# A change to a kernel

A Trainium2 kernel in Tile. Each change is traced through the code before it is run; then its result is given, and at the end why.

## The inputs

From the reference program:

~~~python
D_MODEL = 1024
BATCH = 1
SEQ = 2048
DEPTH = 1
D_INNER = D_MODEL
HEAD_DIM = 64
N_HEADS = D_INNER // HEAD_DIM
N_MIXERS = 2
GRID_W = 64
NA_ROWS = 8
NA_COLS = 16
NA_QBLOCK = 16
NA_KBLOCK = NA_QBLOCK + NA_COLS
DIL_PAIRS = ((128, 1), (512, 4), (2048, 16))
N_DIL_GROUPS = len(DIL_PAIRS)
RMS_EPS = 1e-6
NEG_INF = -1e30
kernel_name = "hybrid_natten_dilated_encoder"
_drawn_inputs = setup_inputs
def setup_inputs(seed: int = 0) -> dict:
    key = jax.random.key(seed)
    ks = jax.random.split(key, 10)
    f32 = jnp.float32
    n_in_a = 4 * D_INNER
    n_in_b = (3 * N_DIL_GROUPS + 1) * D_INNER
    return {
        "x": jax.random.normal(ks[0], (BATCH, SEQ, D_MODEL), f32),
        "norm_0": 1.0 + 0.02 * jax.random.normal(ks[1], (D_MODEL,), f32),
        "w_in_0": jax.random.normal(ks[2], (D_MODEL, n_in_a), f32) * D_MODEL ** -0.5,
        "rpb_0": 0.02 * jax.random.normal(ks[3], (N_HEADS, 2 * NA_ROWS - 1, 2 * NA_COLS - 1), f32),
        "w_out_0": jax.random.normal(ks[4], (D_INNER, D_MODEL), f32) * D_INNER ** -0.5,
        "norm_1": 1.0 + 0.02 * jax.random.normal(ks[5], (D_MODEL,), f32),
        "w_in_1": jax.random.normal(ks[6], (D_MODEL, n_in_b), f32) * D_MODEL ** -0.5,
        "w_out_1": jax.random.normal(ks[7], (D_INNER, D_MODEL), f32) * D_INNER ** -0.5,
        "norm_f": 1.0 + 0.02 * jax.random.normal(ks[8], (D_MODEL,), f32),
    }
def setup_inputs(seed=0):
    import zlib
    import numpy as np
    out = dict(_drawn_inputs(seed))
    spreads = {}
    factors = {'norm_0': 8.0, 'rpb_0': 24.106, 'norm_f': 8.985}
    for name, (base, spread) in spreads.items():
        noise = np.random.default_rng([zlib.crc32(name.encode()), seed]).standard_normal(out[name].shape)
        drawn = base * np.exp(spread * noise) if base else spread * noise
        out[name] = __import__('jax').numpy.asarray(drawn.astype(out[name].dtype))
    for name, factor in factors.items():
        out[name] = (out[name] * factor).astype(out[name].dtype)
    return out
~~~

## The kernel

This version passes the check below. Parts that the changes do not touch are left out, as marked.

~~~python
from contextlib import ExitStack
import numpy as np
import concourse.bass as bass
import concourse.tile as tile
from concourse import mybir
from concourse._compat import with_exitstack
from concourse.masks import make_identity
F32 = mybir.dt.float32
F32R = mybir.dt.float32r
BF16 = mybir.dt.bfloat16
I32 = mybir.dt.int32
AF = mybir.ActivationFunctionType
OP = mybir.AluOpType
PSUM = bass.MemoryType.PSUM
DRAM = bass.MemoryType.DRAM
S, D, H, HD = 2048, 1024, 16, 64
ROWS, GW, KH, KW = 32, 64, 8, 16
NK = D // 128
# ... lines 19 to 23 left out
KEY_ROWS = [(0, 11), (4, 19), (12, 27), (20, 32)]
HALF_KEYS = [((0, 8), (0, 11)), ((4, 15), (8, 19)), ((12, 23), (16, 27)), ((20, 31), (24, 32))]
TABLES = [(0, 0, 8), (4, 0, 11), (28, 24, 32)]
HALF_TABLE = [(0, 1), (1, 1), (1, 1), (1, 2)]
TAB_N = [(k1 - k0) * 24 for _, k0, k1 in TABLES]
FOURS = [(0, 1, 6, 7), (2, 3, 4, 5)]
EDGE = 8
KINDS = {"q": 0, "k": 4, "v": 8, "g": 12}
# ... lines 32 to 48 left out
def build(ctx, tc, x, xr, xt, wg, tab, w_out, n0, nf, out):
    nc = tc.nc
    ctx.enter_context(tc.manual_schedule())
    dram = ctx.enter_context(tc.tile_pool(name="dram", bufs=1, space=DRAM))
    qd = [dram.tile([128, S], F32, name=f"qd{p}") for p in range(NP)]
    kd = [dram.tile([128, S], F32, name=f"kd{p}") for p in range(NP)]
    sgd = [dram.tile([128, S], F32, name=f"sgd{p}") for p in range(NP)]
    vd = [dram.tile([4, S, 128], F32, name=f"vd{u}") for u in range(2)]
    ogd = [dram.tile([128, 4, NP, 128], F32, name=f"ogd{T}") for T in range(4)]
    wod = {f: dram.tile([128, 4, 2, 512], F32, name=f"wod{f}") for f in ("T1", "T2", "T3", "T4")}
    def pool(name, bufs):
        p = ctx.enter_context(tc.tile_pool(name=name, bufs=bufs))
        return lambda shape, dt, nm: p.tile(shape, dt, name=nm, tag=name)
    one = ctx.enter_context(tc.tile_pool(name="one", bufs=1))
    xs = pool("xs", 32)
    wp = pool("wp", 8)
    raw = pool("raw", 6)
    kp = pool("kp", 2)
    qp = pool("qp", 2)
    vp = pool("vp", 2)
    vhalf = []
    def vh(shape, dt, nm):
        if not vhalf:
            t = vp([128, 1024], dt, nm)
            vhalf.extend((t[:, :512], t[:, 512:]))
        return vhalf.pop(0)
    sp = pool("sp", 2)
    xp = pool("xp", 8)
    mkp = pool("mkp", 1)
    pt = pool("pt", 1)
    emp = pool("emp", 2)
    ep = pool("ep", 2)
    def sixths():
# ... lines 82 to 87 stand in the diff
    banks = ctx.enter_context(tc.tile_pool(name="banks", bufs=8, space=PSUM))
    def bank(n, name):
        return banks.tile([128, n], F32, name=name, tag="bank")
    z = ev([128, 512], BF16, "z")
    nc.vector.memset(z, 0.0)
    zp = bank(512, "zp")
    for _ in range(8):
        nc.tensor.matmul(zp, z[:, :128], z, start=True, stop=True)
    ident = one.tile([128, 128], F32, name="ident")
    make_identity(nc, ident)
    ones = one.tile([128, 128], F32, name="ones")
    nc.vector.memset(ones, 1.0)
    onesr = one.tile([128, 128], F32R, name="onesr")
    rt = one.tile([128, 16], F32, name="rt")
    rth = one.tile([128, 8], F32, name="rth")
    g0 = one.tile([128, NK], F32, name="g0")
    accs = [one.tile([128, 512], F32, name=f"acc{i}") for i in range(2)]
    nc.scalar.dma_start(g0, n0)
    def rsqrt(y, m, n):
        h = tiny.tile([128, 8], I32, name="h")[:, :n]
        a = tiny.tile([128, 8], F32, name="a")[:, :n]
        nc.vector.tensor_scalar(h, m.bitcast(I32), 1, None, op0=OP.arith_shift_right)
        nc.vector.tensor_scalar(y.bitcast(I32), h, -1, 0x5F3759DF, op0=OP.mult, op1=OP.add)
        for _ in range(3):
            nc.vector.tensor_tensor(a, y, y, OP.mult)
            nc.vector.scalar_tensor_tensor(a, a, -0.5, m, op0=OP.mult, op1=OP.mult)
            nc.vector.scalar_tensor_tensor(y, a, 1.5, y, op0=OP.add, op1=OP.mult)
    hh, hl = {}, {}
    rb = {}
    raws, wh, wl, asked_at = {}, {}, {}, {}
    woh, wol = {}, {}
    def load_item(it):
        kind, a, b = it
        t = raws[it] = raw([128, 512], F32, "raw")
        asked_at[it] = now()
        if kind == "w":
            nc.sync.dma_start(t, wg[a[0], :, 512 * b:512 * b + 512])
        else:
            nc.sync.dma_start(t, w_out[a * 128:(a + 1) * 128, b * 512:(b + 1) * 512])
    def use_item(it):
        kind, a, b = it
        state["event"] = clock[0]
        t = raws.pop(it)
        if kind == "w":
            t = t.rearrange("p (k c) -> p k c", c=256)
            if a[0] == WV[0]:
                wh[b], wl[b] = wp([128, 2, 512], F32R, "wh"), wp([128, 2, 512], F32R, "wl")
            o = (a[0] - WV[0]) * 256
            split_to(wh[b][:, :, o:o + 256], wl[b][:, :, o:o + 256], t, None)
        else:
            h, l = xs([128, 512], F32R, "woh"), xs([128, 512], F32R, "wol")
            woh[a, b], wol[a, b] = h, l
            nc.scalar.activation(h, t, AF.Copy)
            nc.vector.tensor_tensor(l, t, h.bitcast(F32), OP.subtract)
# ... lines 142 to 148 left out
    def stats(c):
        ss = rows.pop(c)
        m = tiny.tile([128, 8], F32, name="m")[:, :4]
        nc.vector.tensor_tensor(m, ss[:, 0:8:2], ss[:, 1:8:2], OP.add)
        nc.vector.tensor_scalar(m, m, 1.0 / D, EPS, op0=OP.mult, op1=OP.add)
        rsqrt(rt[:, 4 * c:4 * c + 4], m, 4)
        if c < 2:
            nc.vector.tensor_scalar(rth[:, 4 * c:4 * c + 4], rt[:, 4 * c:4 * c + 4], 0.5, None, op0=OP.mult)
    dgs = {}
    def diagonal(c):
        dg = ev([128, 512], F32, "dg")
        for i in range(4):
            nc.vector.tensor_scalar(dg[:, i * 128:(i + 1) * 128], ident, rt[:, 4 * c + i:4 * c + i + 1], None,
                                    op0=OP.mult)
        dgs[c] = h, l = ev([128, 512], F32R, "dgh"), ev([128, 512], F32R, "dgl")
        nc.scalar.activation(h, dg, AF.Copy)
        nc.vector.tensor_tensor(l, dg, h.bitcast(F32), OP.subtract)
    def spread_rstd(c):
        p = bank(512, "prb")
        h, l = dgs.pop(c)
        nc.tensor.matmul(p, onesr, h, start=True, stop=False)
        nc.tensor.matmul(p, onesr, l, start=False, stop=True)
        rb[c] = rbp([128, 512], F32, "rb")
        if c < 2:
            nc.scalar.activation(lay("k", rb[c]), of("k", p), AF.Copy)
        else:
            nc.scalar.activation(rb[c], p, AF.Copy)
    def reorder_rstd(c):
        t = rbp([128, 512], F32, "rb")
        nc.scalar.activation(t.rearrange("p (s r c) -> p s r c", r=8, c=8),
                             rb[c].rearrange("p (r s c) -> p s r c", s=8, c=8), AF.Copy)
# ... lines 180 to 182 left out
    WV = KINDS["v"] + 2, 1
    items = [("w", (WV[0] + a, 1), b) for b in range(4) for a in range(2)]
    items += [("o", a, b) for b in range(2) for a in range(NK)]
# ... lines 186 to 193 left out
    def load_ahead():
        while state["loaded"] < min(len(items), state["used"] + AHEAD):
            load_item(items[state["loaded"]])
            state["loaded"] += 1
    def consume(n, asked=False, turn=False):
        for _ in range(n):
# ... lines 200 to 210 left out
        while it in items[state["used"]:]:
# ... lines 212 to 219 left out
    def store(key, lag, f):
        n = len(later)
        while n and later[n - 1][0] > clock[0] + lag:
            n -= 1
        later.insert(n, (clock[0] + lag, key, f))
    def due(n):
        clock[0] += n
        while later and later[0][0] <= clock[0]:
            later.pop(0)[2]()
    written = set()
    def must(*keys):
        assert all(k in written for k in keys), keys
# ... lines 232 to 240 left out
    def give(kind, hp, c, t, bank_=False):
        while sum(e[1][0] in "kqg" for e in later) > 1:
# ... lines 243 to 245 left out
        to, at = (lambda o: lay(kind, o), of(kind, t)) if bank_ else (lambda o: o, t)
# ... lines 247 to 256 left out
    def evac_v(u, t, p):
        v = ev([128, 512], F32, "v")
        nc.scalar.activation(v, p, AF.Copy, scale=rth[:, t:t + 1] if t < 8 else 0.5)
        dst = vd[u].rearrange("h n d -> n h d")[t * 128:t * 128 + 128]
        written.add(("v", u, t))
        store(("v", u, t), 8, lambda: nc.sync.dma_start(dst, v.rearrange("p (h d) -> p h d", h=4)))
    order7 = (1, 6, 2, 7, 5, 4, 3)
    uses = {1: ("A11", "B11"), 2: ("A12", "B21"), 3: ("S4", "B22"), 4: ("A22", "T4"),
            5: ("S1", "T1"), 6: ("S2", "T2"), 7: ("S3", "T3")}
    quarter = {"A11": 0, "A12": 1, "A21": 2, "A22": 3}
    def seven_products(us, c0, X1, also):
        seq = [(n, P) for n in range(len(us)) for P in order7]
        last = len(us) - 1
        A, F, B, U = {}, {}, {}, {}
        made = [0]
# ... lines 272 to 285 left out
        def product(n, P):
# ... lines 287 to 291 left out
            for k in range(4):
                c = slice(k * 128, k * 128 + 128)
                for m in range(3):
                    nc.tensor.matmul(B[n, P], t[:, int(m == 2), c], x[k][int(m == 1)],
                                     start=P in (1, 6, 5) and k == 0 and m == 0, stop=k == 3 and m == 2,
                                     skip_group_check=True)
# ... lines 298 to 302 left out
        def add(n, i, P):
            kind = us[n][0]
            U[n, i] = xp([128, 512], F32, "u")
            nc.vector.tensor_tensor(lay(kind, U[n, i]), of(kind, B[n, P]), lay(kind, U[n, 1]), OP.add)
# ... lines 307 to 313 left out
        def ahead(i, lead=6):
            n, j = divmod(i, 7)
            if j == 5 and n + 2 <= last:
                for f in ("A21", "A22", "A11"):
                    load_w(n + 2, f)
            if j == 0 and n + 1 <= last:
                load_w(n + 1, "A12")
            while made[0] < len(seq) and made[0] <= i + lead:
                form(*seq[made[0]])
                made[0] += 1
            f = {0: "S1", 1: "S2", 2: "S3", 4: "S4"}.get(j)
            if f and n + 1 <= last:
                sum_(n + 1, f)
        def run():
            then = []
            for i, (n, P) in enumerate(seq):
# ... lines 330 to 334 left out
                elif P == 6:
                    add(n, "2", 6)
                elif P == 2:
                    if c0 == 0:
                        evac(kind, 2 * j, c0, B[n, 2], then)
                    else:
                        then.append(lambda kind=kind, j=j, p=B[n, 2]: give(kind, 2 * j, c0, p, True))
                elif P == 7:
                    add(n, "3", 7)
                elif P == 5:
                    out_(n, 1, c0 + 1, 5, U[n, "3"], then)
                elif P == 4:
                    out_(n, 1, c0, 4, U[n, 1], then)
                elif P == 3:
                    out_(n, 0, c0 + 1, 3, U[n, "2"], then)
                for f in now:
                    f()
                ahead(i)
# ... lines 353 to 355 left out
        return ahead, run
    def gain(f, k):
        r = 4 * (int(f[1]) - 1) + k
        return g0[:, r:r + 1]
    def load_x(c0, f, k, to, cols=slice(0, 512)):
        r, c = int(f[1]) - 1, int(f[2]) - 1 + c0
        nc.sync.dma_start(to[:, cols], xt[(4 * r + k) * 128:(4 * r + k + 1) * 128, c * 512 + cols.start:c * 512 + cols.stop])
    def normed(f, c, k, t):
        nc.vector.scalar_tensor_tensor(t, t, gain(f, k), rb[c], op0=OP.mult, op1=OP.mult)
    def split_to(h, l, t, scale):
        if scale is None:
            nc.scalar.activation(h, t, AF.Copy)
            nc.vector.tensor_tensor(l, t, h.bitcast(F32), OP.subtract)
        else:
            nc.scalar.activation(h, t, AF.Copy, scale=scale)
            nc.vector.scalar_tensor_tensor(l, t, scale, h.bitcast(F32), op0=OP.mult, op1=OP.subtract)
    VR, W = {}, {}
    def load_v0(u, a, b, t=None, cols=slice(0, 512), by=nc.sync):
        key = u, a, b
        if key not in VR:
            VR[key] = t or raw([128, 512], F32, "raw")
        o = 512 * b
        by.dma_start(VR[key][:, cols], wg[KINDS["v"] + 2 * u + a, :, o + cols.start:o + cols.stop])
    def split_v(u, a, b, ks=(0, 1), by=None, fresh=True):
        t = VR[u, a, b].rearrange("p (k c) -> p k c", c=256)
        if ks[0] == 0 and (a == 0 if by is None else a == 1) and fresh:
            W[u, b] = wp([128, 2, 512], F32R, "wh"), wp([128, 2, 512], F32R, "wl")
        s, k = slice(a * 256, a * 256 + 256), slice(ks[0], ks[-1] + 1)
        h, l = W[u, b][0][:, k, s], W[u, b][1][:, k, s]
        if by is None:
            nc.scalar.activation(h, t[:, k], AF.Copy)
        else:
            by.tensor_copy(h, t[:, k])
        nc.vector.tensor_tensor(l, t[:, k], h.bitcast(F32), OP.subtract)
        if (a, ks[-1]) == (1, 1):
            for a in range(2):
                del VR[u, a, b]
    ps = {}
    def values_of(X1, u, ts, ks):
        for t in ts:
            if ks[0] == 0:
                ps[t] = bank(512, "pv")
        for k in ks:
            x = X1["B%d%d" % (k // 4 + 1, ts[0] // 4 % 2 + 1)][k % 4]
            h, l = W[u, k // 2][0][:, k % 2], W[u, k // 2][1][:, k % 2]
            for m, (a, b) in enumerate(((x[0], h), (x[0], l), (x[1], h))):
                for t in ts:
                    o = slice(t % 4 * 128, t % 4 * 128 + 128)
                    nc.tensor.matmul(ps[t], a[:, o], b, start=k == 0 and m == 0, stop=k == NK - 1 and m == 2)
                    due(1)
    def fours(p, n, dt):
        t = p([128, n * 512], dt, "four")
        return [t[:, i * 512:i * 512 + 512] for i in range(n)]
    def places_of(slots):
        for a in slots:
            yield from fours(*a, F32R) if isinstance(a, tuple) else [a]
    RW = {}
    def weights_ahead(k, i):
        b = RW.setdefault(k, {})
        if i == 0:
            t = mkp([128, 3, 512], F32, "raww")
            b.update(zip(("B11", "B12", "B21", "B22"), [t[:, j] for j in range(3)] + [lp([128, 512], F32, "raww")]))
            for f, t in b.items():
                r, c = int(f[1]) - 1, int(f[2]) - 1
                nc.sync.dma_start(t, w_out[(4 * r + k) * 128:(4 * r + k + 1) * 128, c * 512:c * 512 + 512])
        if 3 <= i <= 6:
            to, x_, y_, o = (("B22", "B22", "B12", OP.subtract), ("B12", "B12", "B11", OP.subtract),
                             ("B11", "B11", "B22", OP.add), ("B21", "B21", "B11", OP.subtract))[i - 3]
            nc.vector.tensor_tensor(b[to], b[x_], b[y_], o)
        if 7 <= i <= 10:
            f, t = (("T2", b["B11"]), ("T3", b["B22"]), ("T1", b["B12"]), ("T4", b["B21"]))[i - 7]
            h, l = ev([128, 512], F32R, "wh"), t.bitcast(F32R)
            split_to(h, l, t, None)
            for m, v in enumerate((h, l)):
                written.add(("wo", k, f, m))
                store(("wo", k, f, m), 6, lambda m=m, v=v: nc.sync.dma_start(wod[f][:, k, m], v.bitcast(F32)))
    X2 = {}
    L2 = {}
# ... lines 434 to 441 stand in the diff
        land["x12"] += fours(kp, 2, F32)
# ... lines 443 to 449 stand in the diff
            if f == "T1":
                X1.setdefault(f, []).append((xs([128, 512], F32R, "h"), xs([128, 512], F32R, "l")))
            elif f[0] == "T":
                X1.setdefault(f, []).append((next(slots), next(slots)))
            split_to(*X1[f][k], t, scale and gain(scale, k))
        rows_in = {}
        def load_rows(*hs):
            for t, j in hs:
                rows_in[t, j] = row_at.pop(0)
                nc.sync.dma_start(rows_in[t, j], xr[t * 128:t * 128 + 128, 512 * j:512 * j + 512])
        def square_rows(*hs):
            for t, j in hs:
                row_at.append(rows_in.pop((t, j)))
                square(t, j, row_at[-1])
        def also(n, i):
            m = n + len(us) - 1
            if (m, i) == (4, 0):
                reorder_rstd(0)
                reorder_rstd(1)
            if m < 8 and i == 2:
                more_rows[m] = xp([128, 512], F32, "row"), xp([128, 512], F32, "row")
                for j in range(2):
                    nc.sync.dma_start(more_rows[m][j], xr[(8 + m) * 128:(9 + m) * 128, 512 * j:512 * j + 512])
            if m < 8 and i == 6:
                for j, t in enumerate(more_rows.pop(m)):
                    square(8 + m, j, t)
                if m in (3, 7):
                    stats(2 + m // 4)
            if (n, i) == (-3, 1):
                diagonal(2)
            if (n, i) == (-3, 3):
                spread_rstd(2)
            if (n, i) == (-3, 5):
                spot2 = mkp([128, 3, 512], F32, "spot")
                L2["x11"] = [spot2[:, k] for k in range(3)] + [lp([128, 512], F32, "land")]
                for k in range(4):
                    load_x(2, "x11", k, L2["x11"][k])
            if (n, i) == (-2, 2):
                L2["x21"] = [xp([128, 512], F32, "land") for _ in range(4)]
                for k in range(4):
                    load_x(2, "x21", k, L2["x21"][k])
# ... lines 491 to 493 left out
            if (n, i) == (-3, 4):
                diagonal(3)
            if n == 0:
                if i == 0:
                    for a, b in ((0, 0), (1, 0), (0, 1)):
                        load_v0(0, a, b)
                    X2["B11"] = [(xs([128, 512], F32R, "h"), xs([128, 512], F32R, "l")) for _ in range(4)]
                    for k in (0, 1):
                        split_to(*X2["B11"][k], L2["x11"][k], None)
                elif i == 1:
                    for a, b in ((1, 1), (0, 2), (1, 2)):
                        load_v0(0, a, b)
                    for k in (2, 3):
                        split_to(*X2["B11"][k], L2["x11"][k], None)
                    split_v(0, 0, 0)
                    split_v(0, 1, 0)
                elif i == 2:
                    X2["B21"] = [(xs([128, 512], F32R, "h"), xs([128, 512], F32R, "l")) for _ in range(4)]
                    split_v(0, 0, 1)
                elif i == 3:
                    split_v(0, 1, 1)
                    L2["x12"] = [vh([128, 512], F32, "land") for _ in range(4)]
                    for k in range(4):
                        load_x(2, "x12", k, L2["x12"][k])
                    for a in range(2):
                        load_v0(0, a, 3)
                elif i in (4, 5):
                    for k in (0, 1) if i == 4 else (2, 3):
                        split_to(*X2["B21"][k], L2["x21"][k], None)
                    if i == 5:
                        split_v(0, 0, 2)
                        split_v(0, 1, 2)
        norms = {(-2, 3): ("x11", 0), (-2, 5): ("x11", 1), (-1, 0): ("x11", 2), (-1, 1): ("x11", 3),
                 (-1, 3): ("x21", 0), (-1, 4): ("x21", 1), (-1, 5): ("x21", 2), (-1, 6): ("x21", 3)}
        ahead, run = seven_products(us, 0, X1, also)
        parts_ = slice(0, 256), slice(256, 512)
        load_v0(0, 0, 0, cols=parts_[0], by=nc.scalar)
        load_x(0, "x11", 0, land["x11"][0], parts_[0])
        nc.scalar.activation(onesr, ones, AF.Copy)
        load_v0(0, 1, 0, cols=parts_[0])
        load_x(0, "x11", 0, land["x11"][0], parts_[1])
        load_v0(0, 0, 0, cols=parts_[1])
        load_v0(0, 1, 0, cols=parts_[1])
        load("x11", 1)
        for b in (1, 2, 3):
            for j in range(2):
                for a in range(2):
# ... lines 541 to 646 stand in the diff
        x22 = [xp([128, 512], F32, "land") for _ in range(4)]
        sixth = sixths()
        for k in range(4):
            load_x(2, "x22", k, x22[k])
        slots = {"T2": places_of([(emp, 4)] + [(kp, 2)] * 2),
                 "T3": places_of([(sp, 1)] * 2 + sixth),
                 "T4": places_of([(vh, 1)] * 4 + [(emp, 4)])}
        def also(n, i):
            if then:
                then.pop(0)()
            if -10 <= n < -2:
                weights_ahead(*divmod(7 * (n + 10) + i, 14))
            if (n, i) == (-1, 5):
                again = mkp([128, 3, 512], F32, "again")
                L2["x12"] = [again[:, k] for k in range(3)] + [lp([128, 512], F32, "again")]
                for k in range(4):
                    load_x(2, "x12", k, L2["x12"][k])
            if n == 0:
                if i == 0:
                    load_ahead()
                    for f in (load_tab(0, 0), load_k(0, 0), load_q(0, 0)):
                        f()
                    for k in range(4):
                        normed("x12", 3, k, L2["x12"][k])
                if i in (1, 2, 3):
                    consume(1)
                if i == 4:
                    consume(1)
                    X2["B12"] = [(xs([128, 512], F32R, "h"), xs([128, 512], F32R, "l")) for _ in range(4)]
                if i in (4, 5):
                    for k in (0, 1) if i == 4 else (2, 3):
                        split_to(*X2["B12"][k], L2["x12"][k], None)
                if i in (5, 6):
                    consume(2)
        ahead, run = seven_products(units_two, 2, X2, also)
        def pair(u, ts, *do):
            for b in range(4):
                values_of(X2, u, ts, (2 * b, 2 * b + 1))
                if b < len(do):
                    do[b]()
        def both(*fs):
            return lambda: [f() for f in fs]
        def block(f, x, *ks):
            def g():
                if f not in X2:
                    X2[f] = [(xs([128, 512], F32R, "h"), xs([128, 512], F32R, "l")) for _ in range(4)]
                for k in ks:
                    normed(f, 3, k, x[k])
                    split_to(*X2[f][k], x[k], None)
            return g
        def w(u, b):
            return lambda: [split_v(u, a, b) for a in range(2)]
        def lw(u, *bs):
            return lambda: [load_v0(u, a, b) for b in bs for a in range(2)]
        def v(u, *ts):
            return lambda: [evac_v(u, t, ps[t]) for t in ts]
        def t123(*ks):
            def g():
                for k in ks:
                    a, b, c = x11[k], x12[k], x22[k]
                    e = nc.gpsimd if k == 3 else nc.vector
                    e.tensor_tensor(c, c, b, OP.subtract)
                    e.tensor_tensor(b, b, a, OP.subtract)
                    e.tensor_tensor(a, a, c, OP.add)
            return g
        def t4(*ks):
            def g():
                for k in ks:
                    nc.gpsimd.tensor_tensor(x21[k], x21[k], x11[k], OP.subtract)
            return g
        def form(f, x, *ks):
            def g():
                for k in ks:
                    h, l = next(slots[f]), next(slots[f])
                    X2.setdefault(f, []).append((h, l))
                    split_to(h, l, x[k], None)
            return g
        def t1(*ks):
            def g():
                for k in ks:
                    split_to(*X2["B12"][k], x12[k], None)
                X2["T1"] = X2["B12"]
            return g
        pair(0, (8, 9), both(w(0, 3), lambda: spread_rstd(3)), block("B12", x12, 0, 1), block("B12", x12, 2, 3),
             block("B22", x22, 0, 1))
        pair(0, (10, 11), both(v(0, 8, 9), block("B22", x22, 2, 3)), both(t123(0), t123(3)), t123(1), t123(2))
        pair(0, (12, 13), v(0, 10, 11), form("T3", x22, 0, 1), both(form("T3", x22, 2, 3), lambda: ahead(-9, -1)),
             form("T2", x11, 0, 1))
        pair(0, (14, 15), both(v(0, 12, 13), form("T2", x11, 2, 3), lambda: ahead(-8, -1)), lambda: ahead(-7, -1),
             both(lambda: ahead(-6, -1), lambda: ahead(-5), t1(0, 1)), both(lambda: ahead(-4), lambda: ahead(-3), lambda: ahead(-2)))
        ahead(-1)
        then = [both(v(0, 14, 15), t1(2, 3)), both(t4(0, 1, 2, 3), form("T4", x21, 0)), form("T4", x21, 1, 2), form("T4", x21, 3)]
        run()
        for k in range(NK):
            for c in (2, 3):
                hh[k, c], hl[k, c] = X2["B%d%d" % (k // 4 + 1, c - 1)][k % 4]
    def values_left():
        for t in range(8, 16):
            c, o = t // 4, slice(t % 4 * 128, t % 4 * 128 + 128)
            p = bank(512, "pv")
# ... lines 747 to 750 left out
            for k in range(NK):
# ... lines 752 to 757 left out
                h, l = wh[k // 2][:, k % 2], wl[k // 2][:, k % 2]
                for m, (x_, w_) in enumerate(((hh[k, c], h), (hh[k, c], l), (hl[k, c], h))):
# ... lines 760 to 764 left out
    KT, VT, QT, EM, SG = {}, {}, {}, {}, {}
# ... lines 766 to 770 left out
    def slot(T, p):
        return 7 if p == lastp[T] else p - (p > lastp[T])
# ... lines 773 to 801 left out
    def load_tab(p, T):
        def table():
            used = sorted(set(HALF_TABLE[T]))
            at = 4 * sum(TAB_N[:used[0]])
# ... lines 806 to 830 left out
    def scores(i, between=None):
# ... lines 832 to 834 left out
        for C in cs:
# ... lines 836 to 839 left out
            for h, b in enumerate(FOURS[C % 2]):
                at = EDGE + (b - 1) * 8 + (k0 - KEY_ROWS[T][0]) * GW
# ... lines 842 to 849 left out
        for j, (C, pst) in enumerate(got):
            X[i, C], XF[i, C] = zip(*[room(T, C, s) for s in range(2)])
            for s in range(2):
                o = 2 * j + s
                ps, em = (v.rearrange("p (s k) -> p s k", s=3) for v in (pst[s], EM[p, T, HALF_TABLE[T][C // 2], C % 2, s]))
# ... lines 855 to 871 left out
    def turns(m):
# ... lines 873 to 875 left out
        to = t.rearrange("p (s j h c q) -> p s j h c q", s=2, j=3, c=4, h=2)
        for j in range(3):
            b = [bank(512, f"ph{h}") for h in range(2)]
            at = [x.rearrange("p (s c q) -> p s c q", s=2, c=4) for x in b]
# ... lines 880 to 929 left out
    tiles = S // 256
# ... lines 931 to 979 left out
    def finish(n):
# ... lines 981 to 986 left out
        def scale():
# ... lines 988 to 1000 left out
    def run_roots():
        while roots and (roots[0][0] <= clock[0] or ended[0]):
            _, n, root, scale, send = roots.pop(0)
# ... lines 1004 to 1030 left out
    def outputs():
# ... lines 1032 to 1035 left out
        def ahead(k, i=0):
            n = ready["loaded"]
            if n < tiles and place[n] <= k + 4 and og_ready(n):
                more_og()
            if ready["res"] < min(squared[0] + RES_BUFS, k + 3, len(turns_)):
                more_rows()
            n = ready["split"]
            ready["turn"] = k
            if ended[0] and n < ready["loaded"] and place[n] <= k + 2 and now() - loaded_at[n] >= 28 and whole(n):
                split_og(n)
                ready["split"] += 1
# ... lines 1047 to 1086 left out
    A, F, B, U, R, STF = {}, {}, {}, {}, {}, {}
# ... lines 1088 to 1125 left out
    def product_o(n, P):
        if P in (1, 6, 5):
# ... lines 1128 to 1131 left out
        for k in range(4):
            c = slice(k * 128, k * 128 + 128)
            for m in range(3):
                nc.tensor.matmul(B[n, P], t[:, int(m == 2), c], WO[uses[P][1], k][int(m == 1)],
                                 start=P in (1, 6, 5) and k == 0 and m == 0, stop=k == 3 and m == 2,
                                 skip_group_check=True)
# ... lines 1138 to 1149 left out
    def finish_o(n, a):
# ... lines 1151 to 1155 left out
        def scale(c):
# ... lines 1157 to 1189 left out
    def evac_o(n, P):
# ... lines 1191 to 1206 left out
        elif P == 7:
# ... lines 1208 to 1211 left out
            waits.pop(n, lambda: None)()
# ... lines 1213 to 1248 left out
    def tail():
# ... lines 1250 to 1256 left out
        def at(t, f, *a):
            store(("tail",), t, lambda: f(*a))
# ... lines 1259 to 1278 left out
        for n, P in order_t:
# ... lines 1280 to 1372 left out
def kernel(**inputs):
# ... lines 1374 to 1376 left out
    xp = x.reshape(4, 8, 8, 8, D).transpose(0, 2, 1, 3, 4).reshape(S, D)
    xc = x.reshape(ROWS, 8, 8, D).transpose(0, 2, 1, 3).reshape(S, D)
    w = np.asarray(inputs["w_in_0"]).reshape(NK, 128, NU, 256).transpose(2, 1, 0, 3)
    wg = np.array([w[u] if KINDS["v"] <= u < KINDS["g"] else w[u].reshape(128, NK, 2, 128).transpose(0, 2, 1, 3).reshape(128, NK, 256)
# ... lines 1381 to 1392 left out
    args = [nc.dram_tensor(f"in_{n}_dram", a.shape, mybir.dt.from_np(a.dtype), kind="ExternalInput").ap()
            for n, a in arrays.items()]
    args.append(nc.dram_tensor("out_0_dram", (S, D), F32, kind="ExternalOutput").ap())
# ... lines 1396 to 1400 left out
~~~

## The check

Each version is built for the chip and then run in the instruction-level simulator with its race detector on. The run must end, and the outputs must be finite and agree with the reference within bounds. A version can fail by a data race, a semaphore race, a deadlock, NaN or inf, wrong values, a read of memory that it has not written, or a refusal by the build. The simulator fills memory that was never written with NaN and refuses most reads of bytes that still belong to an earlier tile. Tile gives a tile its slot at its first write; tiles of one tag take their slots in the order in which the code first writes them, while other ready work may be reordered; a deadlock over slots is found when the kernel is built.

## Change 1, to the kernel above

~~~diff
--- before.py
+++ after.py
@@ -82,6 +82,7 @@
         t = pt([128, 3072], F32R, "sixths")
         return [t[:, i * 512:i * 512 + 512] for i in range(6)]
     lp = pool("lp", 1)
+    more = pool("more", 2)
     ev = pool("ev", 8)
     rbp = pool("rbp", 3)
     tiny = ctx.enter_context(tc.tile_pool(name="tiny", bufs=6))
@@ -434,8 +435,13 @@
     more_rows = {}
     def stage_one():
         us = [("k", j) for j in range(4)] + [(k, j) for j in range(4) for k in "qg"]
+        for u, a, b in ((0, a, b) for b in range(4) for a in range(2)):
+            VR[u, a, b] = xs([128, 512], F32, "raw")
+        for a, b in ((a, b) for b in range(3) for a in range(2)):
+            VR[1, a, b] = raw([128, 512], F32, "raw")
+        VR[1, 0, 3], VR[1, 1, 3] = accs
         X1 = {f: [(xs([128, 512], F32R, "h"), xs([128, 512], F32R, "l")) for _ in range(4)]
-              for f in ("B12", "B11", "B21", "B22")}
+              for f in ("B11", "B21", "B22")}
         spot = mkp([128, 3, 512], F32, "spot")
         land = {f: [p([128, 512], F32, "land") for _ in range(4)] for f, p in (("x22", xp), ("x11", vh))}
         land["x12"] = fours(kp, 2, F32)
@@ -443,7 +449,7 @@
         sixth = sixths()
         land["x21"] = [spot[:, k] for k in range(3)] + [lp([128, 512], F32, "land")]
         row_at = fours(emp, 4, F32) + fours(emp, 4, F32)
-        slots = places_of([(emp, 4)] * 2 + [(sp, 1)] * 2 + sixth[:2] + [(vh, 1)] * 4 + sixth[2:] + [(kp, 2)] * 2)
+        slots = places_of([(sp, 1)] * 2 + sixth + [(emp, 4)] * 2 + [(vh, 1)] * 4 + [(kp, 2)] * 2)
         def load(f, k):
             load_x(0, f, k, land[f][k])
         def split(f, t, k, scale=None):
@@ -541,106 +547,213 @@
                     if b == 1:
                         load_v0(0, a, b, cols=parts_[j])
                     elif j == 0:
-                        load_v0(0, a, b, ev([128, 512], F32, "raw") if b == 3 else None)
+                        load_v0(0, a, b)
                 load("x%d1" % (b // 2 + 1), (2 * b + j) % 4)
+        for b in range(2):
+            for a in range(2):
+                load_v0(1, a, b)
+                load_v0(1, a, b + 2)
+                load("x22", 2 * b + a)
         for k in range(4):
             load("x12", k)
         halves_of = lambda c: [(4 * c + t, j) for t in range(4) for j in range(2)]
-        load_rows(*halves_of(0)[:6])
+        load_rows(*halves_of(0))
+        U = {}
+        blocks = {"A11": (0, 0), "A12": (0, 2), "A21": (1, 0), "A22": (1, 2)}
+        places_v = {"S1": "A22", "S2": "A11", "S3": "A21", "S4": "A12"}
+        WV_ = {}
+        def raw_v(f, a, b):
+            u, o = blocks[f]
+            return VR[u, a, o + b]
+        def sum_v(f, *qs):
+            x, y, o = {"S1": ("A21", "A22", OP.add), "S2": ("A22", "A11", OP.subtract),
+                       "S3": ("A11", "A21", OP.subtract), "S4": ("A12", "A11", OP.subtract)}[f]
+            for a, b in qs:
+                nc.vector.tensor_tensor(raw_v(places_v[f], a, b), raw_v(x, a, b), raw_v(y, a, b), o)
+        def form_v(f, b, as_=(0, 1)):
+            if as_[0] == 0:
+                WV_[f, b] = wp([128, 2, 512], F32R, "wh"), wp([128, 2, 512], F32R, "wl")
+            for a in as_:
+                t = raw_v(places_v.get(f, f), a, b).rearrange("p (k c) -> p k c", c=256)
+                s = slice(a * 256, a * 256 + 256)
+                split_to(WV_[f, b][0][:, :, s], WV_[f, b][1][:, :, s], t, None)
+        bank_of = {1: 1, 2: 1, 3: 3, 6: 6, 7: 6, 4: 6, 5: 5}
+        B = {}
+        plan = []
+        step = [0]
+        def products_v(P, ts, ks):
+            f = uses[P][0]
+            for t in ts:
+                if P == bank_of[P] and ks[0] == 0:
+                    B[P, t] = bank(512, "pv")
+                for k in ks:
+                    x = X1[uses[P][1]][k]
+                    h, l = (w[:, k % 2] for w in WV_[f, k // 2])
+                    for m, (a, b) in enumerate(((x[0], h), (x[0], l), (x[1], h))):
+                        while plan and plan[0][0] <= step[0]:
+                            plan.pop(0)[1]()
+                        nc.tensor.matmul(B[bank_of[P], t], a[:, t * 128:t * 128 + 128], b,
+                                         start=P == bank_of[P] and k == 0 and m == 0, stop=k == 3 and m == 2,
+                                         skip_group_check=True)
+                        due(1)
+                        step[0] += 1
+        def send_v(u, t, v):
+            dst = vd[u].rearrange("h n d -> n h d")[t * 128:t * 128 + 128]
+            written.add(("v", u, t))
+            store(("v", u, t), 8, lambda: nc.sync.dma_start(dst, v.rearrange("p (h d) -> p h d", h=4)))
+        def scaled(u, t, v):
+            nc.scalar.activation(v, v, AF.Copy, scale=rth[:, t:t + 1])
+            send_v(u, t, v)
+        def keep_v(t):
+            U[1, t] = xp([128, 512], F32, "u")
+            nc.scalar.activation(U[1, t], B[1, t], AF.Copy)
+        def add_v(to, P, t, x, made=None):
+            U[to, t] = made or U[x, t]
+            nc.vector.tensor_tensor(U[to, t], B[bank_of[P], t], U[x, t], OP.add)
+        def t3(*ks):
+            for k in ks:
+                nc.vector.scalar_tensor_tensor(land["x22"][k], land["x22"][k], gain("x22", k), T2[k], op0=OP.mult, op1=OP.subtract)
+        def t2(*ks):
+            for k in ks:
+                nc.vector.scalar_tensor_tensor(T2[k], land["x11"][k], gain("x11", k), land["x22"][k], op0=OP.mult, op1=OP.add)
+        def y12(*ks):
+            for k in ks:
+                T2[k] = ev([128, 512], F32, "y")
+                nc.scalar.activation(T2[k], land["x12"][k], AF.Copy, scale=gain("x12", k))
+        def t1(*ks):
+            for k in ks:
+                nc.vector.tensor_tensor(land["x12"][k], land["x12"][k], land["x11"][k], OP.subtract)
+        def t4(*ks):
+            for k in ks:
+                d = land["x21"][k]
+                nc.vector.scalar_tensor_tensor(d, d, gain("x21", k), T2[k], op0=OP.mult, op1=OP.subtract)
+        T2 = {}
+        spare = [ep([128, 512], F32, "u") for _ in range(2)] + [more([128, 512], F32, "u") for _ in range(2)]
+        def cut(f, x, *ks):
+            for k in ks:
+                split(f, T2[k] if f == "T2" else land[x][k], k, x if f[0] == "B" else "x11" if f == "T1" else None)
+        def reload(a, b):
+            VR["A22", a, b] = raw([128, 512], F32, "raw")
+            o = 512 * (b + 2)
+            nc.sync.dma_start(VR["A22", a, b], wg[KINDS["v"] + 2 + a, :, o:o + 512])
+        def form_22(b):
+            WV_["A22", b] = wp([128, 2, 512], F32R, "wh"), wp([128, 2, 512], F32R, "wl")
+            for a in range(2):
+                s = slice(a * 256, a * 256 + 256)
+                split_to(WV_["A22", b][0][:, :, s], WV_["A22", b][1][:, :, s],
+                         VR["A22", a, b].rearrange("p (k c) -> p k c", c=256), None)
+        qs = [(a, b) for b in range(2) for a in range(2)]
+        def at(n, f, *a):
+            plan.append((n, lambda: f(*a)))
+            plan.sort(key=lambda e: e[0])
         for k in range(4):
-            load("x22", k)
-        for k in range(NK):
+            at(14 + 6 * k, cut, "B21", "x21", k)
+        for b in range(2):
+            at(20 + 12 * b, form_v, "A12", b)
+        for t in range(4):
+            at(31 + 6 * t, keep_v, t)
+        for i, q in enumerate(qs):
+            at(50 + 6 * i, sum_v, "S1", q)
+            at(51 + 6 * i, sum_v, "S2", q)
+            at(52 + 6 * i, sum_v, "S4", q)
+            at(53 + 6 * i, cut, "B22", "x22", i)
+        for b in range(2):
+            at(64 + 10 * b, form_v, "S4", b)
+        at(76, square_rows, *halves_of(0)[:4])
+        for k in range(4):
+            at(80 + 4 * k, y12, k)
+            at(82 + 4 * k, t3, k)
+            at(84 + 4 * k, t2, k)
+            at(100 + 4 * k, cut, "T2", None, k)
+        at(96, square_rows, *halves_of(0)[4:])
+        at(97, load_rows, *halves_of(1))
+        at(98, stats, 0)
+        for b in range(2):
+            at(112 + 10 * b, form_v, "S2", b)
+        for t in range(4):
+            at(120 + 3 * t, lambda t=t: evac_v(0, t, B[1, t]))
+        for t in range(4):
+            at(120 + 6 * t + 7, lambda t=t: add_v(3, 3, t, 1, spare[t]))
+        for i, q in enumerate(qs):
+            at(146 + 4 * i, sum_v, "S3", q)
+        for k in range(4):
+            at(150 + 4 * k, cut, "T3", "x22", k)
+        for b in range(2):
+            at(160 + 10 * b, form_v, "S3", b)
+        for i, (a, b) in enumerate(qs):
+            at(184, reload, a, b)
+        for t in range(4):
+            at(144 + 12 * t + 13, add_v, 3, 6, t, 3)
+        at(136, square_rows, *halves_of(1)[:4])
+        at(144, square_rows, *halves_of(1)[4:])
+        for k in range(4):
+            at(180 + 2 * k, t1, k)
+            at(190 + 3 * k, cut, "T1", "x12", k)
+            at(194 + 3 * k, t4, k)
+            at(206 + 4 * k, cut, "T4", "x21", k)
+        at(210, stats, 1)
+        for b in range(2):
+            at(216 + 8 * b, form_22, b)
+        for t in range(4):
+            at(192 + 12 * t + 13, lambda t=t: add_v("3", 7, t, 1, ev([128, 512], F32, "u3")))
+        for b in range(2):
+            at(256 + 8 * b, form_v, "S1", b)
+        for t in range(4):
+            at(240 + 12 * t + 13, add_v, 1, 4, t, 1)
+            at(240 + 12 * t + 17, lambda t=t: scaled(1, t, U[1, t]))
+        at(270, ahead, -9, -1)
+        at(276, ahead, -8, -1)
+        at(282, diagonal, 0)
+        at(288, ahead, -7, -1)
+        at(292, ahead, -6, -1)
+        at(296, lambda: spread_rstd(0))
+        at(297, diagonal, 1)
+        at(301, ahead, -5)
+        at(308, ahead, -4)
+        at(312, lambda: spread_rstd(1))
+        at(316, ahead, -3)
+        at(322, ahead, -2)
+        at(330, ahead, -1)
+        def last_v(t):
+            add_v(3, 5, t, 3)
+            add_v("3", 5, t, "3")
+        for t in range(4):
+            at(288 + 12 * t + 13, last_v, t)
+            at(288 + 12 * t + 18, lambda t=t: [scaled(0, 4 + t, U[3, t]), scaled(1, 4 + t, U["3", t])])
+        for k in range(2):
             if k == 0:
+                WV_["A11", 0] = wp([128, 2, 512], F32R, "wh"), wp([128, 2, 512], F32R, "wl")
                 for h in range(2):
-                    if h == 0:
-                        split_v(0, 1, 0, (0,), nc.vector)
-                    split_to(*(t[:, parts_[h]] for t in X1["B11"][0]), land["x11"][0][:, parts_[h]], gain("x11", 0))
-                    if h == 0:
-                        split_v(0, 0, 0, (0,), fresh=False)
-                    values_of(X1, 0, (2 * h, 2 * h + 1), (0,))
+                    for a in ((1, 0) if h == 0 else ()):
+                        t = raw_v("A11", a, 0).rearrange("p (k c) -> p k c", c=256)
+                        s = slice(a * 256, a * 256 + 256)
+                        hi, lo = (w[:, :1, s] for w in WV_["A11", 0])
+                        if a:
+                            nc.vector.tensor_copy(hi, t[:, :1])
+                        else:
+                            split_to(*(t_[:, parts_[h]] for t_ in X1["B11"][0]), land["x11"][0][:, parts_[h]], gain("x11", 0))
+                            nc.scalar.activation(hi, t[:, :1], AF.Copy)
+                        nc.vector.tensor_tensor(lo, t[:, :1], hi.bitcast(F32), OP.subtract)
+                    if h:
+                        split_to(*(t_[:, parts_[h]] for t_ in X1["B11"][0]), land["x11"][0][:, parts_[h]], gain("x11", 0))
+                    products_v(1, (2 * h, 2 * h + 1), (0,))
                 continue
-            elif k == 1:
-                split_v(0, 0, 0, (1,))
-                split_v(0, 1, 0, (1,))
-            elif k % 2 == 0:
-                split_v(0, 0, k // 2)
-                split_v(0, 1, k // 2)
-            f = "x%d1" % (k // 4 + 1)
-            split("B" + f[1:], land[f][k % 4], k % 4, f)
-            values_of(X1, 0, (0, 1, 2, 3), (k,))
-        for k in range(4):
-            split("B12", land["x12"][k], k, "x12")
-        square_rows(*halves_of(0)[:6])
-        load_rows(*halves_of(0)[6:])
-        for a, b in ((0, 0), (1, 0), (0, 1), (1, 1)):
-            load_v0(1, a, b)
-        values_of(X1, 0, (4, 5), range(4))
-        for k in range(4):
-            split("B22", land["x22"][k], k, "x22")
-        square_rows(*halves_of(0)[6:])
-        load_rows(*halves_of(1)[:4])
-        values_of(X1, 0, (4, 5), range(4, 8))
-        stats(0)
-        for t in range(4):
-            evac_v(0, t, ps[t])
-        square_rows(*halves_of(1)[:4])
-        load_rows(*halves_of(1)[4:])
-        for a, b in ((0, 2), (1, 2), (0, 3), (1, 3)):
-            load_v0(1, a, b, ev([128, 512], F32, "raw") if b == 3 else None)
-        for b in range(4):
-            values_of(X1, 0, (6, 7), (2 * b, 2 * b + 1))
-            if b == 0:
-                split_v(1, 0, 0)
-                split_v(1, 1, 0)
-                square_rows(*halves_of(1)[4:])
-                stats(1)
-                for t in (4, 5):
-                    evac_v(0, t, ps[t])
-            else:
-                split_v(1, 0, b)
-                split_v(1, 1, b)
-        for k in range(4):
-            y = ev([128, 512], F32, "y")
-            a, b, c = land["x11"][k], land["x12"][k], land["x22"][k]
-            nc.scalar.activation(y, b, AF.Copy, scale=gain("x12", k))
-            nc.vector.tensor_tensor(b, b, a, OP.subtract)
-            nc.vector.scalar_tensor_tensor(c, c, gain("x22", k), y, op0=OP.mult, op1=OP.subtract)
-            nc.vector.scalar_tensor_tensor(a, a, gain("x11", k), c, op0=OP.mult, op1=OP.add)
-        for t in (6, 7):
-            evac_v(0, t, ps[t])
-        def tile_v(t, *do):
-            values_of(X1, 1, (t,), range(NK))
-            for f in do:
-                f()
-        def t4():
-            for k in range(4):
-                d = land["x21"][k]
-                nc.vector.scalar_tensor_tensor(d, d, gain("x21", k), land["x11"][k], op0=OP.mult, op1=OP.subtract)
-        def some(f, x, *ks):
-            return lambda: [split(f, land[x][k], k) for k in ks]
-        def slot(*is_):
-            return lambda: [ahead(i, -1) for i in is_]
-        def t1(*ks):
-            return lambda: [split("T1", land["x12"][k], k, "x11") for k in ks]
-        v = lambda t: lambda: evac_v(1, t, ps[t])
-        tile_v(4, some("T2", "x11", 0, 1, 2, 3))
-        tile_v(5, v(4), t4, slot(-9), some("T3", "x22", 0, 1))
-        tile_v(6, v(5), some("T3", "x22", 2, 3), slot(-8, -7))
-        tile_v(7, v(6), lambda: diagonal(0), some("T4", "x21", 0), slot(-6))
-        tile_v(0, v(7), lambda: spread_rstd(0), some("T4", "x21", 1), lambda: diagonal(1))
-        tile_v(1, v(0), lambda: spread_rstd(1), t1(0, 1, 2))
-        tile_v(2, v(1), t1(3), some("T4", "x21", 2, 3))
-        values_of(X1, 1, (3,), (0, 1))
-        v(2)()
-        ahead(-5)
-        values_of(X1, 1, (3,), (2, 3))
-        ahead(-4)
-        ahead(-3)
-        values_of(X1, 1, (3,), (4, 5))
-        ahead(-2)
-        values_of(X1, 1, (3,), (6, 7))
-        ahead(-1)
-        v(3)()
+            for a in range(2):
+                t = raw_v("A11", a, 0).rearrange("p (k c) -> p k c", c=256)
+                s = slice(a * 256, a * 256 + 256)
+                split_to(*(w[:, 1:, s] for w in WV_["A11", 0]), t[:, 1:], None)
+            cut("B11", "x11", 1)
+            products_v(1, range(4), (1,))
+        form_v("A11", 1)
+        cut("B11", "x11", 2, 3)
+        products_v(1, range(4), (2, 3))
+        for P in (2, 3):
+            products_v(P, range(4), (0, 1))
+            products_v(P, range(4), (2, 3))
+        for P in (6, 7, 4, 5):
+            products_v(P, range(4), range(4))
+        while plan:
+            plan.pop(0)[1]()
         run()
     def stage_two():
         x12, x11, x21 = L2["x12"], L2["x11"], L2["x21"]
~~~

### Trace

1. The diff, hunk by hunk.
 - Hunk 1 adds `more = pool("more", 2)`, an SBUF tag with two slots.
 - Hunk 2 (start of `stage_one`) takes eight `xs` tiles named "raw" and six `raw` tiles, binds `VR[1, 0, 3], VR[1, 1, 3] = accs`, and drops "B12" from `X1`, leaving 12 pairs.
 - Hunk 3 reorders `slots`: `sp`x2, six sixths, two `emp` fours, four `vh`, two `kp` fours.
 - Hunk 4 replaces the loads, the value products (now a seven-product scheme for 8 row tiles), their PSUM use ("pv" banks), stats, diagonals, `ahead` calls and evacuations with a `plan` keyed by matmul step.

2. Slot count of `xs` (32 bufs). Eight raw plus 12 pairs (24) gives 32. "T1" in the printed `split` adds `X1.setdefault(f, []).append((xs(...), xs(...)))`, four pairs, 8 more tiles. These would take the slots of the eight raw tiles if slots rotate in order of first write. Are those raws finished by then? VR[0,*,*] hold A11 (b 0,1) and A12 (b 2,3). `places_v` puts S2 in A11 and S4 in A12. S2 is split by `form_v` at 112 and 122; S3 is formed from "A11","A21" at 146–158.

3. Order of in-place sums. At 50+6i: S1 = A21+A22, written into A22. At 51+6i: S2 = A22−A11 with `raw_v("A22")`, which now holds S1 = A21+A22. Strassen-Winograd has S2 = S1 − A11, so this is right. S4 at 52+6i: `("A12","A11")`, but S2 was written into A11's place one step before, so it computes A12 − S2. Winograd's S4 = A12 − S2, so right. S3 at 146: A21 place subtracted from the A11 place (S2); Winograd's S3 = A11 − A21 needs original A11. The code gives S2 − A21 = A21+A22−A11−A21 = A22−A11. That is the negative of A11 − A22 in this variant.

4. Which variant holds? `uses` pairs are 1:(A11,B11), 2:(A12,B21), 3:(S4,B22), 4:(A22,T4), 5:(S1,T1), 6:(S2,T2), 7:(S3,T3). Here the V names are: S1 = A21+A22; S2 = S1−A11; S3 should be A11−A21 with T3 = B22−B12. S3's operands at 146 are the A11 and A21 places. With A11 overwritten by S2, S3 = (A21+A22−A11) − A21 = A22 − A11. Is A11 really overwritten? `places_v = {"S1": "A22", "S2": "A11", ...}` and `raw_v(places_v[f], a, b)` writes `VR[0, a, b]`. 5. Checking that against the outputs. The tile `U[1]` for unit 1 is P1+P6+P7+P4. With T2 = B11+B22−B12 (`t2` after `t3`) and T4 = B21−T2 (`t4`), P1+P6+P4 leaves A21·(B11+B22−B12) − A11·(B22−B12) + A22·B21. So P7 must be (A11−A21)(B22−B12). The code's S3 is A22−A11, because `at(51 + 6 * i, sum_v, "S2", q)` precedes `at(146 + 4 * i, sum_v, "S3", q)` and nothing reloads A11; `reload` fetches only A22. P1's 48 matmuls (4 tiles x 4 k x 3) end before step 50, and the S2 entries at 51 to 69 come before S3's at 146, so S2 has certainly replaced A11. Values of unit 1 are finite and grossly wrong if the kernel runs.

6. The other combinations. U[3] = P1+P3+P6+P5, which is C12; it reads bank 6 before P7 in the order written. U["3"] = P1+P6+P7+P5, C22 with the right S3. Bank 1 gets P1+P2, and `evac_v(0, t, B[1, t])` sends C11. Only S3 is off.

7. PSUM. `bank_of` puts P2 on P1's bank and P7, P4 on P6's. `start=P == bank_of[P] and k == 0 and m == 0` sets the flag once per bank, and each "pv" bank is a tile of 2 KiB. Adding across products therefore rests on the written bits staying set, as the Trainium skill's PSUM page describes for a matmul without `first_mm`; the hardware allows a vector read in the middle when synchronised. Eight bank slots hold 4+4 live tiles: bank 1 is read at 120–129, bank 3 from 127, before P6's and P5's banks rotate on. This part is consistent.

8. `raw` slots (6). The six VR[1] tiles fill them. `reload` at 184 takes four new ones, replacing VR[1,·,0] and VR[1,·,1], the A21/S3 places. Their last listed read is `form_v("S3")` at 160 and 170, so the four slots come free. `accs` hold (1,·,3) and their S1 is last read at 264.

9. The `xs` tiles' lifetime, continuing step 2. Removed code took raws through `load_v0` and `split_v`, which ends in `del VR[u, a, b]`. The new code calls neither `split_v` nor any `del` for the A11/A12 raws: `form_v` and `raw_v` only read VR. So after the value products, VR still has keys (0, a, b) for all eight xs tiles.

10. Who meets those keys next? The untouched `also`, run from `run()`, has at n == 0: `load_v0(0, a, b)` for (0,0),(1,0),(0,1), then (1,1),(0,2),(1,2), then `for a in range(2): load_v0(0, a, 3)`. In `load_v0`, `if key not in VR: VR[key] = t or raw(...)` is skipped, since every key is present. `by.dma_start(VR[key][:, cols], ...)` then writes the old xs tiles, not fresh `raw` ones, and `split_v(0, 0, 0)` reads them on ScalarE and VectorE. Lines 491–493 are left out of `also`; they are not relied on.

11. Can T1 obtain slots? `cut("T1", "x12", k)` at 190–199 first-writes 8 xs tiles, numbers 33–40. The first 32 are the eight raws plus the pairs of B11, B21, B22. Those pairs are read in `seven_products` for every unit, including the last, so they free nothing early. The eight raws are accessed again at n == 0 of the last unit, as step 10 shows, and a tile's release depends on all its accessors. So all 32 slots are held until the middle of the last unit or later.

12. Does the circle close? T1's `split_to` runs ScalarE's activation first, in written order under `manual_schedule`. It waits for a raw's release; that release waits for `split_v` on ScalarE in the last unit, later on the same in-order queue. P5 of the first unit also needs T1 before the later products. No instruction frees a slot: the first T1 write waits on its own successors.

13. Remaining places. `ev` (8) takes four "y" tiles, four "u3", dg tiles and "v" tiles in turn; `ep` and `more` give four spares. `more` adds two 2 KiB tiles, 4 KiB per partition; pool totals cannot be formed from printed lines. `vh` tiles for "x11" are in VP's two tiles before T places reuse them, after `t1` at 186. The new operands on VectorE are SBUF or a single PSUM input, which is legal.

14. Weighing. Two faults were found. The stale VR keys leave T1 without a slot, a cycle expected on every schedule and met when the kernel is built. The S3 formed from an overwritten A11 gives wrong values, met only if the kernel could run. The first is earlier, so the forecast is a deadlock at build, with wrong values as the next candidate.

Verdict before the run: it deadlocks (chance of passing: 3 in 100).

### Result

The version deadlocked.

~~~text
DeadlockException: Deadlock detected!
Tile h_702 (needed by I-704, InstActivation from kernel.py::371) is waiting for a slot of tag 'xs' of pool 'xs' (bufs=32); all of that tag's slots are held by h_189, h_191, h_193, h_195, h_197, h_199, h_201, h_203, h_205, h_207, h_209, h_211, l_190, l_192, l_194, l_196, l_198, l_200, l_202, l_204, l_206, l_208, l_210, l_212, raw_175, raw_176, raw_177, raw_178, raw_179, raw_180, raw_181, raw_182.
If the tiles on a line above must be live at the same time, raise bufs= for their tag or give some of them another tag.
  line 1509, in kernel: with tile.TileContext(nc) as tc:
~~~

## Trying a fix

Steps 10 to 12 hold. h_702 is the first T1 tile; the 32 holders are raw_175 to raw_182 and the 24 tiles h_189 to l_212 of B11, B21 and B22. The eight keys left in VR must go before run(). Step 5's fault is mended too: S3 must read A11 before S2 replaces it.

~~~diff
--- before.py
+++ after.py
@@ -655,4 +655,5 @@
         for i, q in enumerate(qs):
             at(50 + 6 * i, sum_v, "S1", q)
+            at(51 + 6 * i, sum_v, "S3", q)
             at(51 + 6 * i, sum_v, "S2", q)
             at(52 + 6 * i, sum_v, "S4", q)
@@ -675,6 +676,4 @@
         for t in range(4):
             at(120 + 6 * t + 7, lambda t=t: add_v(3, 3, t, 1, spare[t]))
-        for i, q in enumerate(qs):
-            at(146 + 4 * i, sum_v, "S3", q)
         for k in range(4):
             at(150 + 4 * k, cut, "T3", "x22", k)
@@ -755,4 +754,5 @@
         while plan:
             plan.pop(0)[1]()
+        VR.clear()
         run()
     def stage_two():
~~~

With VR empty, load_v0 takes fresh raw tiles in the last unit, so the eight xs tiles end at the S2 split at 122 and T1 gets slots. S3 is A11 minus A21, since the stable sort keeps S1, S3, S2, S4 in order. No pool or tag is added. The risk is a hidden fault: T4 now holds vh places until P4 of the last unit while L2["x12"] wants them at i == 3, and the space total rests on left-out lines. Chance of passing: 77 in 100.

The patched version passed the check.

The patched version passed, though it was not run on a chip. That confirms both edits together: the eight `xs` tiles are released in time for T1, and the outputs agree with the reference. The forecast's worry about `vh` places and the space total did not come true. The patch cures the fault for the check and gives up no part of the change. Neither edit was run alone, so the run does not prove either by itself.

## Why change 1 failed

The rule that decides the case is Tile's: a tile's slot is released only after all accesses to that tile, however late in the code they stand. Before the change `split_v` ended each pair with `del VR[u, a, b]`, so the last unit's loads took fresh `raw` tiles, and B12's eight tiles in `xs` had their last reads in the value products, ahead of T1.

The second fault has its own rule: sums formed in place must read an operand before its place is overwritten. Before the change the values were multiplied directly, and no sums of their weights were formed in place.

On a chip. The build stops while the instructions are being ordered, so no program exists and nothing reaches a chip.

The trace in hindsight. The trace's forecast was right. Steps 9 to 12 decided it: no `del`, then `load_v0` meeting old keys, then T1 as tiles 33 to 40 and the closed circle. Step 2's "slots rotate in order of first write" does not hold, since slots come from a free pool, and it was not needed for the finding. Step 11's "until the middle of the last unit or later" is too late for some of the tiles: P1 reads B11's eight last at `i == 0`, and `split_v(0, 0, 0)` and `split_v(0, 1, 0)` read two of the raws last at `i == 1`. That is still in the last unit, after T1 in the written order, so the circle stands.

The second fault, in steps 3 to 5, recounts correctly: S3 came to A22 − A11 where A11 − A21 is needed. No run shows its effect alone, since the first build stopped before any values and the patched version mends both. The patched version's pass settles the doubts over slots and over step 13's space total.

To carry over. When a change preloads tiles into a dictionary that later code fills under an "if key not in" guard, check that the keys are removed after the last use; otherwise the later loads extend the old tiles' lives and hold their slots. Where sums are formed in place, also check that each operand is read before its place is overwritten.
